# A change to a kernel

A Trainium2 kernel in raw Bass. Each change is traced through the code before it is run; then its result is given, and at the end why.

## The inputs

From the reference program:

~~~python
D_MODEL = 1024
BATCH = 1
SEQ = 256
DEPTH = 2
CHUNK = 64
N_MIXERS = 2
POOL_WINDOWS = (2, 4, 8, 16)
N_POOL_GROUPS = len(POOL_WINDOWS)
POOL_GROUP_DIM = D_MODEL // N_POOL_GROUPS
HEAD_DIM = 64
N_HEADS = D_MODEL // HEAD_DIM
Q_BLOCK = 128
D_FF_DENSE = ((8 * D_MODEL // 3 + 127) // 128) * 128
N_EXPERTS = 8
TOP_K = 2
D_FF_EXPERT = 7 * D_MODEL // 2
RMS_EPS = 1e-6
N_POOL_LAYERS = (DEPTH + 1) // 2
N_ATTN_LAYERS = DEPTH // 2
N_DENSE_LAYERS = (DEPTH + 1) // 2
N_MOE_LAYERS = DEPTH // 2
NEG_INF = -1e30
kernel_name = "hybrid_pool_fox_moe_trunk"
_drawn_inputs = setup_inputs
def setup_inputs(seed: int = 0) -> dict:
    key = jax.random.key(seed)
    ks = jax.random.split(key, 16)
    D, H = D_MODEL, N_HEADS
    def nrm(k, shape, fan_in):
        return jax.random.normal(k, shape, jnp.float32) * (fan_in ** -0.5)
    x = jax.random.normal(ks[0], (BATCH, SEQ, D), jnp.float32)
    norm_g = 1.0 + 0.05 * jax.random.normal(ks[1], (DEPTH, 4, D), jnp.float32)
    pool_w = nrm(ks[2], (N_POOL_LAYERS, N_POOL_GROUPS, POOL_GROUP_DIM, POOL_GROUP_DIM), POOL_GROUP_DIM)
    pool_scale = 1.0 + 0.1 * jax.random.normal(ks[3], (N_POOL_LAYERS, D), jnp.float32)
    attn_w_in = nrm(ks[4], (N_ATTN_LAYERS, D, 3 * D + H), D)
    attn_b_f = 3.0 + 0.5 * jax.random.normal(ks[5], (N_ATTN_LAYERS, H), jnp.float32)
    attn_w_out = nrm(ks[6], (N_ATTN_LAYERS, D, D), D)
    ffn_w_gate = nrm(ks[7], (N_DENSE_LAYERS, D, D_FF_DENSE), D)
    ffn_w_up = nrm(ks[8], (N_DENSE_LAYERS, D, D_FF_DENSE), D)
    ffn_w_down = nrm(ks[9], (N_DENSE_LAYERS, D_FF_DENSE, D), D_FF_DENSE)
    moe_w_router = nrm(ks[10], (N_MOE_LAYERS, D, N_EXPERTS), D)
    moe_w_gate = nrm(ks[11], (N_MOE_LAYERS, N_EXPERTS, D, D_FF_EXPERT), D)
    moe_w_up = nrm(ks[12], (N_MOE_LAYERS, N_EXPERTS, D, D_FF_EXPERT), D)
    moe_w_down = nrm(ks[13], (N_MOE_LAYERS, N_EXPERTS, D_FF_EXPERT, D), D_FF_EXPERT)
    return {"x": x, "norm_g": norm_g, "pool_w": pool_w, "pool_scale": pool_scale,
            "attn_w_in": attn_w_in, "attn_b_f": attn_b_f, "attn_w_out": attn_w_out,
            "ffn_w_gate": ffn_w_gate, "ffn_w_up": ffn_w_up, "ffn_w_down": ffn_w_down,
            "moe_w_router": moe_w_router, "moe_w_gate": moe_w_gate,
            "moe_w_up": moe_w_up, "moe_w_down": moe_w_down}
def setup_inputs(seed=0):
    import zlib
    import numpy as np
    out = dict(_drawn_inputs(seed))
    spreads = {}
    factors = {}
    for name, (base, spread) in spreads.items():
        noise = np.random.default_rng([zlib.crc32(name.encode()), seed]).standard_normal(out[name].shape)
        drawn = base * np.exp(spread * noise) if base else spread * noise
        out[name] = __import__('jax').numpy.asarray(drawn.astype(out[name].dtype))
    for name, factor in factors.items():
        out[name] = (out[name] * factor).astype(out[name].dtype)
    return out
~~~

## The kernel

This version passes the check below. Parts that the changes do not touch are left out, as marked.

~~~python
from contextlib import ExitStack, nullcontext
import numpy as np
import concourse.bass as bass
from concourse import mybir
P = 128
D = 1024
KB = D // P
T = 256
TB = T // P
HALF = 512
POOL_WINDOWS = (2, 4, 8, 16)
POOL_G = len(POOL_WINDOWS)
# ... lines 13 to 20 left out
E = 8
F_EXP = 3584
N_EG = F_EXP // HALF
# ... lines 24 to 34 left out
ROUND_UNITS = 6 * N_EG
PAIRS = E // 2
X_PAIRS = 4
# ... lines 38 to 45 left out
LAST_YG = 10
# ... lines 47 to 60 left out
    for tb in range(TB):
# ... lines 62 to 65 left out
    for tb in range(TB):
# ... lines 67 to 74 left out
    for tb in range(TB):
# ... lines 76 to 83 left out
def is_pair(p, n):
    return isinstance(p, int) and p == n
# ... lines 86 to 89 left out
def trunk(nc, x_d, norm_g, pool_w, pool_scale, w_in, b_f, w_out, ffn_gate, ffn_up, ffn_down,
# ... lines 91 to 98 left out
    with ExitStack() as ctx:
        def sb(name, shape, dt=f32):
            return ctx.enter_context(nc.sbuf_tensor(name, shape, dt))
        def sem(name):
            return ctx.enter_context(nc.semaphore(name))
        with nc.sbuf_tensor("order", [P, 8], f32) as order, nc.sbuf_tensor("order_i", [P, 8], u32) as order_i:
# ... lines 105 to 108 left out
        root_t = sb("root_t", [P, 8, TB])
        rstd = sb("rstd", [P, 8, TB])
        gain_t6 = sb("gain_t6", [P, KB])
        bf = sb("bf", [H, 1])
        with nc.sbuf_tensor("raw_lo", [P, RAW_SLOTS, UNIT], f32r) as raw_lo:
# ... lines 114 to 117 left out
        xn = sb("xn", [P, TB, D])
        with nc.sbuf_tensor("x_t", [P, KB, T], f32) as x_t:
            pass
        with nc.sbuf_tensor("h_e", [P, 2, KB, P], f32r) as h_e:
            pass
        h_hi = sb("h_hi", [P, KB, T], f32r)
        with nc.sbuf_tensor("raw_h", [P, UNIT], f32) as raw_h:
            pass
        with nc.sbuf_tensor("raw_h_lo", [P, UNIT], f32r) as raw_h_lo:
            pass
        with nc.sbuf_tensor("pool_y", [P, TB, D], f32) as pool_y:
            pass
        h_lo = sb("h_lo", [P, KB, T], f32r)
        with nc.sbuf_tensor("o_hi", [P, KB, T], f32r) as o_hi:
            pass
        y = sb("y", [P, TB, D])
        with nc.sbuf_tensor("gain", [P, 2, D], f32) as gain:
# ... lines 135 to 141 left out
        with nc.sbuf_tensor("aT_b2", [P, HALF], f32) as aT_b2:
# ... lines 143 to 145 left out
        with nc.sbuf_tensor("small_w", [P, KB, H + E], f32) as small_w:
# ... lines 147 to 152 left out
        with nc.sbuf_tensor("bands", [P, POOL_G, 3 * P], f32) as bands, \
                nc.sbuf_tensor("scale", [P, D], f32) as scale:
            pass
        with ExitStack() as attn:
            def sa(name, shape, dt=f32):
                return attn.enter_context(nc.sbuf_tensor(name, shape, dt))
            with nc.sbuf_tensor("w_hi_q", [P, UNIT], f32r) as w_hi_q:
# ... lines 160 to 172 left out
            with nc.sbuf_tensor("w_hi_h", [P, UNIT], f32r) as w_hi_h:
                pass
            head_row = sa("head_row", [LO_ROW + H, H, P], f32r)
            with nc.sbuf_tensor("silu_w", [P, HALF], f32) as silu_w, nc.sbuf_tensor("act_w", [P, HALF], f32) as act_w, \
                    nc.sbuf_tensor("aT_hi_w", [P, HALF], f32r) as aT_hi_w, \
                    nc.sbuf_tensor("aT_lo_w", [P, HALF], f32r) as aT_lo_w:
                pass
            with nc.sbuf_tensor("h_whole", [P, KB, T], f32) as h_whole:
                pass
            o_lo = sa("o_lo", [P, KB, T], f32r)
            with nc.sbuf_tensor("norm_rows", [KB, P], f32) as norm_rows, nc.sbuf_tensor("ident8", [KB, KB], f32) as ident8:
                pass
            with nc.sbuf_tensor("w_hi_v", [P, UNIT], f32r) as w_hi_v:
# ... lines 186 to 189 left out
        ye = sb("ye", [P, D])
# ... lines 191 to 213 left out
        with nc.sbuf_tensor("raw_extra_lo", [P, EXTRA_SLOTS - 1, UNIT], f32r) as raw_extra_lo:
            pass
        raw_extra = sb("raw_extra", [P, EXTRA_SLOTS - 1, UNIT])
        bank = [ctx.enter_context(nc.psum_tensor(f"bank{i}", [P, HALF], f32)) for i in range(8)]
# ... lines 218 to 223 left out
        def last_out(tb, half):
            return bank[(3, 5, 6, 7)[2 * tb + half]][:, :]
# ... lines 226 to 229 left out
        b_used = sem("b_used")
# ... lines 231 to 253 left out
        sqrt_done = sem("sqrt_done")
        gain_in = [sem("gain_in0"), sem("gain_in1")]
        out_in = sem("out_in")
        sq_done = sem("sq_done")
# ... lines 258 to 264 left out
        yg_done = sem("yg_done")
        x_done = sem("x_done")
# ... lines 267 to 299 left out
        pairs_done = sem("pairs_done")
        gates_done = sem("gates_done")
        rank_copied = sem("rank_copied")
        sel_done = sem("sel_done")
        gT_psum = sem("gT_psum")
        gT_done = sem("gT_done")
        he_psum = sem("he_psum")
        he_hi_done = sem("he_hi_done")
        he_lo_done = sem("he_lo_done")
        ye_act = sem("ye_act")
        ye_dve = sem("ye_dve")
        sc_psum = sem("sc_psum")
        acc_done = sem("acc_done")
        last_psum = sem("last_psum")
        down_half = sem("down_half")
        sel_ready = sem("sel_ready")
        pool_step = sem("pool_step")
        landed, on_slot = [], [0] * RAW_SLOTS
        for u in range(MOE_U0):
# ... lines 319 to 329 left out
        def of_a(j):
            return j if j < ROUND_UNITS else j + ROUND_UNITS
# ... lines 332 to 384 left out
        def b_cols(s):
            return D if s < N_BG - 1 else HALF
        def j_gate_b(s):
            return ROUND_UNITS + (0, 8, 20, 32)[s]
        def j_up_b(s):
            return ROUND_UNITS + (4, 12, 24, 34)[s]
        def j_down_b(s):
            return ROUND_UNITS + (16, 28, 36, 40)[s]
        def used_b(p, j):
            return p * (2 * ROUND_UNITS) + 2 * (j - ROUND_UNITS + 1)
        def sq_at(n, tb):
            if n == 0:
                return tb + 1
            if n == 7:
                return 20 + 2 * tb + 2
            before, pre = 2 + 6 * ((n - 1) // 2), n % 2 == 0
            if n < 3 or n > 4:
                return before + (4 + tb + 1 if pre else 2 * tb + 2)
            return before + 3 * tb + (3 if pre else 2)
# ... lines 404 to 412 left out
            return t[:, 4 * (b % 2):4 * (b % 2) + 4, (b // 2) * P:(b // 2 + 1) * P]
        def h_at(phase, b):
            return tb_of(b) + 1 if phase == 1 else 2 + 4 * (phase - 2) + b + 1
        def tb_of(b):
            return b // 2
        def input_bank(phase, b):
# ... lines 419 to 424 stand in the diff
            def rows(w, first, blocks, col, n):
                return w[first * P:(first + blocks) * P, col:col + n].rearrange("(b p) n -> p b n", p=P)
            def row_pairs(w, first):
                return w[first * P:(first + 2) * P, :].rearrange("(p b) n -> p (b n)", b=2)[:, None, :]
            def load(u, src, n):
                if u >= RAW_SLOTS:
                    sp.wait_ge(unit_used, u - RAW_SLOTS + 1)
                sp.dma_start(part(raw, u % RAW_SLOTS, n), src).then_inc(raw_in[u % RAW_SLOTS], 16)
            for tb in range(TB):
                sp.dma_start(x[:, tb, :], x_d[0, tb * P:(tb + 1) * P, :]).then_inc(x_in[tb], 16)
            sp.dma_start(bands[:, :, :], bands_d).then_inc(bands_in, 16)
            load(0, pool_w[0].rearrange("g (b p) n -> p (g b) n", p=P), FG)
            sp.dma_start(scale[:, :], pool_scale.to_broadcast([P, D])).then_inc(scale_in, 16)
            sp.dma_start(gain[:, 1, :], norm_g[0, 1:2, :].to_broadcast([P, D])).then_inc(pool_gain_in, 16)
            sp.dma_start(consts[:, :], consts_d).then_inc(consts_in, 16)
            sp.dma_start(gain_t[:, :], norm_g[0, 2, :].rearrange("(k p) -> p k", p=P),
# ... lines 441 to 443 left out
            sp.dma_start(small_w[:, :, 0:H],
                         w_in[0, :, 3 * D:3 * D + H].rearrange("(k p) n -> p k n", p=P)).then_inc(small_in, 16)
            sp.dma_start(small_w[:, :, H:H + E],
                         w_router[0].rearrange("(k p) n -> p k n", p=P)).then_inc(small_in, 16)
            sp.dma_start(gain_t6[:, :], norm_g[1, 2, :].rearrange("(k p) -> p k", p=P),
                         allow_slow_non_contiguous=True).then_inc(small_in, 16)
            sp.dma_start(bf[:, :], b_f.rearrange("o h -> h o")).then_inc(small_in, 16)
            for s in range(1, N_FS):
# ... lines 452 to 455 left out
                for i in range(units_f(s - 1)):
                    load(u_down(s - 1) + i, rows(ffn_down[0], f_block(s - 1) + 2 * i, 2, 0, D), D)
            for i in range(2):
                load(u_down(LAST_FS) + i, rows(ffn_down[0], f_block(LAST_FS) + 2 * i, 2, 0, D), D)
            for i in range(4):
                load(V_U0 + i, rows(w_in[0], 4 * (i % 2), 4, 2 * D + (i // 2) * HALF, HALF), HALF)
            for j in range(H // 2):
                u = QK_U0 + j
                sp.wait_ge(unit_used, u - RAW_SLOTS + 1)
                for i in range(2):
                    sp.dma_start(part(raw, u % RAW_SLOTS, T)[:, :, i * P:(i + 1) * P],
                                 rows(w_in[0], 0, KB, i * D + j * P, P)).then_inc(raw_in[u % RAW_SLOTS], 16)
            for i in range(4):
                load(OUT_U0 + i, rows(w_out[0], 2 * i, 2, 0, D), D)
            def matrix(w, e):
                return w[0, bass.ds(e, 1), :, :].rearrange("a k n -> (a k) n")
            def raw_free(p, j):
                pair, at = divmod(j, PAIR_UNITS)
                if at < ROUND_UNITS:
                    sp.wait_ge(unit_used, p * ROUND_UNITS + (pair * ROUND_UNITS + MOE_U0 + at + 1))
                else:
                    sp.wait_ge(b_used, p * (2 * ROUND_UNITS) + (pair * 2 * ROUND_UNITS + used_b(0, at)))
            def load_e(p, j, src, n):
# ... lines 479 to 481 left out
                elif EXPERT_RING[j] < RAW_SLOTS:
                    sp.wait_ge(unit_used, MOE_U0 - RAW_SLOTS + EXPERT_RING[j] + 1)
                else:
                    sp.wait_ge(*[(unit_used, OUT_U0), (unit_used, OUT_U0 + 1), (unit_used, MOE_U0), (x_done, 6),
                                 (x_done, 6)][EXPERT_RING[j] - RAW_SLOTS])
                sp.dma_start(blocks_of(raw_slot(s), n), src).then_inc(raw_in[s], 16)
            def expert_a(p, e, ahead=0):
                at = ahead * 2 * ROUND_UNITS
                gate_e, up_e, down_e = matrix(moe_gate, e), matrix(moe_up, e), matrix(moe_down, e)
                for s in range(-1, N_BG):
                    if s < N_BG - 1:
                        n, blocks = b_cols(s + 1), KB // units_b(s + 1)
                        for u in range(units_b(s + 1)):
                            load_e(p, at + j_gate(s + 1) + u, rows(gate_e, blocks * u, blocks, (s + 1) * D, n), n)
# ... lines 496 to 498 left out
                    if s < N_BG - 1:
                        for u in range(units_b(s + 1)):
                            load_e(p, at + j_up(s + 1) + u, rows(up_e, blocks * u, blocks, (s + 1) * D, n), n)
# ... lines 502 to 504 left out
            def expert_b(p, e):
                gate_e, up_e, down_e = matrix(moe_gate, e), matrix(moe_up, e), matrix(moe_down, e)
                for s in range(-1, N_BG):
                    if s < N_BG - 1:
                        n, blocks = b_cols(s + 1), KB // units_b(s + 1)
                        for u in range(units_b(s + 1)):
                            load_e(p, j_gate_b(s + 1) + u, rows(gate_e, blocks * u, blocks, (s + 1) * D, n), n)
                        for u in range(units_b(s + 1)):
                            load_e(p, j_up_b(s + 1) + u, rows(up_e, blocks * u, blocks, (s + 1) * D, n), n)
# ... lines 514 to 516 left out
            def of_table(at):
                return sp.value_load(rtab_i[0:1, bass.ds(at, 1)], min_val=0, max_val=E - 1)
            expert_a(0, 0)
            sp.wait_ge(rtab_done, 1)
            pairs = sp.value_load(rtab_i[0:1, 0:1], min_val=PAIRS, max_val=PAIRS + X_PAIRS)
            with sp.Fori(0, pairs) as p:
# ... lines 523 to 534 stand in the diff
                sc.wait_ge(raw_in[source], arrived)
                if used is not None:
                    sc.wait_ge(unit_used, used)
                nc.scalar.activation(to, raw_slot(source), ACT.Copy).then_inc(hi_ready, 1)
            def hi(u):
                split_hi(hi_slot(u), slot_of(u), landed[u], hi_free(u))
            def squares(n, tb):
                if n:
                    sc.wait_ge(x_done, n - 2 + tb + 1)
                if n == 6 and tb == 1:
                    sc.wait_ge(x_front, 1)
                    sc.wait_ge(sq_done, sq_at(6, 0))
                nc.scalar.activation(ye[:, :] if n == 6 else xn[:, tb, :], x[:, tb, :], ACT.Square,
                                     accum_out=sums[:, n, tb, 0:1]).then_inc(sq_done, 1)
            def post_squares(n, tb, source, ready, squared, after=None):
                sc.wait_ge(*ready)
                for half in range(2):
                    if half == 1 and after is not None:
                        sc.wait_ge(yg_done, after)
                    nc.scalar.activation(squared(tb, half), source(tb, half), ACT.Square,
                                         accum_out=sums[:, n, tb, half:half + 1]).then_inc(sq_done, 1)
            def in_xn(tb, half):
                return xn[:, tb, half * HALF:(half + 1) * HALF]
# ... lines 558 to 561 left out
            def input_hi(phase, blocks=range(TB)):
                for b in [2 * tb + i for tb in blocks for i in range(2)]:
                    sc.wait_ge(tr_done, 4 * phase + b + 1)
                    nc.scalar.activation(input_part(h_hi, phase, b), bank_blocks(phase, b),
                                         ACT.Copy).then_inc(h_hi_done, 1)
            def gained(k, columns, tb):
                return nc.scalar.activation(h_whole[:, k, tb * P:(tb + 1) * P], columns, ACT.Copy, scale=gain_t[:, k:k + 1])
            def pooled_squares(tb):
                for half in range(2):
                    sc.wait_ge(y_done, 2 * tb + half + 1)
                    nc.scalar.activation(in_v(tb, half), in_y(tb, half), ACT.Square,
                                         accum_out=sums[:, 1, tb, half:half + 1]).then_inc(sq_done, 1)
            def dense_hi(tb):
# ... lines 575 to 577 left out
                tok = slice(tb * P, (tb + 1) * P)
                nc.scalar.activation(h_hi[:, :, tok], h_whole[:, :, tok], ACT.Copy).then_inc(h_hi_done, 1)
# ... lines 580 to 586 left out
            for half in range(2):
                cols = slice(half * HALF, (half + 1) * HALF)
                nc.scalar.activation(xn[:, 0, cols], x[:, 0, cols], ACT.Copy, scale=rstd[:, 0, 0:1]).then_inc(xn_half, 1)
# ... lines 590 to 593 left out
            for b in (2, 3):
                sc.wait_ge(tr_done, b + 1)
                for i in range(4):
                    k = 4 * (b - 2) + i
                    step = nc.scalar.activation(h_whole[:, k, P:T], bank[b][:, i * P:(i + 1) * P], ACT.Copy,
# ... lines 599 to 620 left out
            nc.scalar.activation(wf2[:, :, 0:H], small_w[:, :, 0:H], ACT.Copy).then_inc(small_hi, 1)
            def silu_dense(s, tb):
# ... lines 623 to 631 left out
                else:
                    nc.scalar.activation(silu_d[tb][:, :], bank[tb][:, :], ACT.Silu,
                                         scale=rstd[:, 2, tb:tb + 1]).then_inc(silu_done, 1)
            def aT_high(to, q):
                sc.wait_ge(aT_psum, q)
                nc.scalar.activation(to[:, :], bank[2][:, :], ACT.Copy).then_inc(aT_hi_done, 1)
            def aT_high_dense(s, tb):
# ... lines 639 to 644 left out
                nc.scalar.activation(aT_dense(s, tb)[0][:, :], bank[2 + tb][:, :], ACT.Copy).then_inc(aT_hi_done, 1)
# ... lines 646 to 680 left out
            for half in range(2):
                sc.wait_ge(unit_used, V_U0 + half + 3)
                for tb in range(TB):
                    nc.scalar.activation(v[:, tb, half * HALF:(half + 1) * HALF], bank[4 + 2 * tb + half][:, :],
                                         ACT.Copy).then_inc(v_done, 1)
                if half == 0:
                    hi(QK_U0 + 1)
            def pT_copy(j):
                for i in range(2):
# ... lines 690 to 692 left out
                    nc.scalar.activation(pT[:, i, :], bank[4 + i][:, 0:3 * P], ACT.Copy).then_inc(pT_done, 1)
            def out_hi(j):
                sc.wait_ge(o_psum, j + 1)
                nc.scalar.activation(o_hi[:, j, :], bank[6][:, 0:T], ACT.Copy).then_inc(o_hi_done, 1)
            for j in range(H // 2):
# ... lines 698 to 701 left out
                nc.scalar.activation(qk[:, 0:T], bank[0][:, 0:T], ACT.Copy, scale=HD ** -0.5).then_inc(q_done, 1)
# ... lines 703 to 719 left out
            nc.scalar.activation(root_t[:, 6, 1:2], root_t[:, 7, 0:1], ACT.Sqrt).then_inc(sqrt_done, 1)
            post_squares(5, 0, attn_out, (y0_psum, 3), in_xn, after=7)
            for half in range(2):
                sc.wait_ge(*((out_half, 1), (unit_used, MOE_U0))[half])
                nc.scalar.activation(in_xn(1, half), attn_out(1, half), ACT.Square,
                                     accum_out=sums[:, 5, 1, half:half + 1]).then_inc(sq_done, 1)
                if half == 0:
                    sc.wait_ge(sq_done, sq_at(5, 1) - 1)
                    nc.scalar.activation(root_t[:, 6, 0:1], sums[:, 5, 1, 0:1], ACT.Copy, scale=1.0 / D,
                                         bias=EPS).then_inc(mean_done, 1)
            sc.wait_ge(mean_done, 1)
            sc.wait_ge(sq_done, sq_at(5, 1))
            nc.scalar.activation(root_t[:, 5, 0:1], sums[:, 5, 1, 1:2], ACT.Sqrt, scale=1.0 / D,
                                 bias=root_t[:, 6, 0:1]).then_inc(sqrt_done, 1)
            def residual_copied(tb):
                for b in (2 * tb, 2 * tb + 1):
                    sc.wait_ge(tr_done, 4 * 3 + b + 1)
                    nc.scalar.activation(input_part(x_t, 3, b), bank_blocks(3, b), ACT.Copy).then_inc(x_t_done, 1)
# ... lines 738 to 740 left out
            sc.wait_ge(sq_done, sq_at(6, 1))
            sc.wait_ge(x_done, 6)
            nc.scalar.activation(root_t[:, 5, :], sums[:, 6, :, 0], ACT.Sqrt, scale=1.0 / D,
                                 bias=root_t[:, 7, 0:1]).then_inc(sqrt_done, 1)
            for j in range(1, 3):
                hi(MOE_U0 + j)
            def he_hi(p, ahead=0):
                for i in range(2):
                    sc.wait_ge(he_psum, p * 3 + (3 * ahead + i + 1))
                    nc.scalar.activation(h_e[:, 0, 4 * i:4 * i + 4, :], bank_blocks(3, 6 + i),
                                         ACT.Copy).then_inc(he_hi_done, 1)
# ... lines 752 to 755 left out
            nc.scalar.activation(root_t[:, 7, 1:2], consts[:, C_ONES:C_ONES + 1], ACT.Silu)
            pairs = [None]
            def pair(p):
                def hi_e(j):
                    split_hi(w_hi[:, (MOE_U0 + j) % SPLIT_SLOTS, :], moe_slot(of_a(j)), moe_landed(p, of_a(j)),
                             p * ROUND_UNITS + (MOE_U0 + j - SPLIT_SLOTS + 1))
                def used(j):
                    return p * ROUND_UNITS + (MOE_U0 + j + 1)
# ... lines 764 to 782 left out
                for s in range(N_BG):
                    hi_to(min(before_transpose(s) + 2, ROUND_UNITS - 1))
                    aT_high_a(s, 0)
                    if s == 1:
                        sc.wait_ge(gT_psum, p * 2 + 1)
                        nc.scalar.activation(gselT[:, :], bank[3][:, 0:T], ACT.Copy).then_inc(gT_done, 1)
                    if s < N_BG - 1:
                        hi_to(last_gate(s + 1) + 2)
                        silu_halves(s + 1)
                        hi_to(j_down(s, 0) + 3)
                        aT_high_a(s, 1)
                sc.wait_ge(he_psum, p * 3 + 3)
                nc.scalar.activation(h_b[:, :, :], bank[6][:, :].rearrange("p (k c) -> p k c", c=CAP_B),
                                     ACT.Copy).then_inc(h_b_done, 1)
                sc.wait_ge(unit_used, used(ROUND_UNITS - 1))
                nc.scalar.activation(ye[:, 0:HALF], bank[4][:, :], ACT.Copy).then_inc(ye_act, 1)
                for s in range(N_BG):
                    n = b_cols(s) // 2
                    sc.wait_ge(b_used, used_b(p, j_gate_b(s) + units_b(s) - 1))
                    sc.wait_ge(act_done, q0 + (N_EG + s))
                    nc.scalar.activation(silu[:, 0:n], bank[0][:, 0:n], ACT.Silu).then_inc(silu_done, 1)
                    if s == 0:
                        sc.wait_ge(gT_psum, p * 2 + 2)
                        nc.scalar.activation(gselT[:, :], bank[3][:, 0:T], ACT.Copy).then_inc(gT_done, 1)
                if is_pair(p, PAIRS - 1):
                    sc.wait_ge(pairs_done, 1)
                    pairs[0] = pair_count(sc, rtab_i)
                with pair_follows(sc, p, pairs):
# ... lines 811 to 818 stand in the diff
            for p in range(PAIRS):
                pair(p)
# ... lines 821 to 833 stand in the diff
            nc.scalar.activation(root_t[:, 5, :], root_t[:, 0, :], ACT.Sqrt).then_inc(sqrt_done, 1)
        @block.vector
        def _(ve):
            steps = [0]
            def link(ins):
                steps[0] += 1
# ... lines 840 to 847 left out
            def lo_half(u, half):
                cols = slice(half * (UNIT // 2), (half + 1) * (UNIT // 2))
# ... lines 850 to 854 left out
            def root(n, first, blocks=1):
                m, m4, r, t, p = (root_t[:, i, first:first + blocks] for i in range(5))
                total = sums[:, n, first:first + blocks, 0]
                ve.wait_ge(sq_done, sq_at(n, first + blocks - 1))
                if n % 2:
                    link(nc.vector.tensor_tensor(total, total, sums[:, n, first:first + blocks, 1], ALU.add))
                nc.vector.tensor_scalar(m4, total, 0.25 / D, 0.25 * EPS, ALU.mult, ALU.add)
                link(nc.vector.tensor_scalar(m, total, 1.0 / D, EPS, ALU.mult, ALU.add))
                link(nc.vector.tensor_scalar(r.bitcast(i32), m.bitcast(i32), -0.5, float(0x5F3759DF),
                                             ALU.mult, ALU.add))
                for scaled, op in ((m, "newton"), (m4, None)):
                    if blocks == 1:
# ... lines 867 to 873 left out
                link(nc.vector.tensor_tensor(p, p, t, ALU.mult))
                last = nc.vector.scalar_tensor_tensor(rstd[:, n, first:first + blocks], p, -15.0 / 16, r,
                                                      ALU.add, ALU.mult)
                if n == 2:
                    last.then_inc(rstd_done, 1)
                elif n == 0 and first == 0:
                    last.then_inc(first_rstd, 1)
                else:
                    link(last)
            def quick_root(n, first, blocks, sqrt_at, mean=False):
                m, half_m, r, t, s = (root_t[:, i, first * (blocks > 1):first * (blocks > 1) + blocks] for i in (0, 1, 2, 3, 5))
                total = sums[:, n, first:first + blocks, 0]
                ve.wait_ge(sq_done, sq_at(n, first + blocks - 1))
                if n % 2:
                    link(nc.vector.tensor_tensor(total, total, sums[:, n, first:first + blocks, 1], ALU.add))
                if mean:
                    nc.vector.tensor_scalar(m, total, 1.0 / D, EPS, ALU.mult, ALU.add).then_inc(mean_done, 1)
                link(nc.vector.tensor_scalar(half_m, total, -0.5 / D, -0.5 * EPS, ALU.mult, ALU.add))
                ve.wait_ge(sqrt_done, sqrt_at)
                link(nc.vector.reciprocal(r, s))
                if blocks == 1:
                    link(nc.vector.scalar_tensor_tensor(t, r, half_m, r, ALU.mult, ALU.mult))
                else:
                    link(nc.vector.tensor_tensor(t, r, r, ALU.mult))
                    link(nc.vector.tensor_tensor(t, t, half_m, ALU.mult))
                link(nc.vector.scalar_tensor_tensor(rstd[:, n, first:first + blocks], t, 1.5, r, ALU.add, ALU.mult))
            def gain_landed(n):
                ve.wait_ge(gain_in[n % 2], 16 * (n // 2 - (1 if n % 2 == 0 else 0)))
            def norm_x(n, tb):
                gain_landed(n)
                nc.vector.scalar_tensor_tensor(xn[:, tb, :], x[:, tb, :], rstd[:, n, tb:tb + 1],
                                               gain[:, n % 2, :], ALU.mult, ALU.mult).then_inc(xn_done, 1)
            def add_normed(n, tb, scaled):
                nc.vector.scalar_tensor_tensor(x[:, tb, :], scaled[:, tb, :], rstd[:, n, tb:tb + 1], x[:, tb, :],
                                               ALU.mult, ALU.add).then_inc(x_done, 1)
            def scale_bank(n, tb, to, source, ready, beside):
# ... lines 910 to 912 left out
                else:
                    ve.wait_ge(sq_done, sq_at(n, tb))
                for half in (1, 0):
                    cols = slice(half * HALF, (half + 1) * HALF)
                    if beside and half == 0:
                        ve.wait_ge(sq_done, sq_at(n, tb) - 1)
                    nc.vector.tensor_tensor(to[:, tb, cols], source(tb, half), gain[:, n % 2, cols],
                                            ALU.mult).then_inc(yg_done, 1)
                yg[0] += 2
            def scaled_ready():
                ve.wait_ge(yg_done, yg[0])
            yg = [0]
            def input_lo(phase, blocks=range(TB)):
                for b in [2 * tb + i for tb in blocks for i in range(2)]:
# ... lines 927 to 931 left out
            nc.vector.memset(root_t[:, 7, 0:1], EPS).then_inc(eps_done, 1)
            def add_halves(tb):
                for half in range(2):
                    cols = slice(half * HALF, (half + 1) * HALF)
                    nc.vector.scalar_tensor_tensor(x[:, tb, cols], pool_y[:, tb, cols], rstd[:, 1, tb:tb + 1], x[:, tb, cols],
                                                   ALU.mult, ALU.add).then_inc((x_half, x_done)[half], 1)
            def dense_lo(tb):
                ve.wait_ge(h_hi_done, h_at(1, 2 * tb))
                tok = slice(tb * P, (tb + 1) * P)
# ... lines 941 to 952 left out
            for half in range(2):
                cols = slice(half * HALF, (half + 1) * HALF)
                nc.vector.tensor_scalar(xn[:, 1, cols], x[:, 1, cols], rstd[:, 0, 1:2], None, ALU.mult).then_inc(xn_half1, 1)
            def pooled(tb):
                for half in range(2):
                    ve.wait_ge(*((pool_psum, tb + 1), ((y0_psum, 1), (unit_used, 1))[tb])[half])
                    cols = slice(half * HALF, (half + 1) * HALF)
# ... lines 960 to 964 left out
                    step = nc.vector.tensor_tensor(pool_y[:, tb, cols], y[:, tb, cols], gain[:, 1, cols], ALU.mult)
                step.then_inc(yg_done, 1)
# ... lines 967 to 1114 left out
            tie, key, place, small, base, cap, big, incl, more, shift, first = (ctab[:, i, :] for i in range(11))
# ... lines 1116 to 1127 left out
            def scaled_half(half):
                cols = slice(half * HALF, (half + 1) * HALF)
                ve.wait_ge(sq_done, sq_at(5, 1) - 1 + half)
                nc.vector.tensor_tensor(v[:, 1, cols], attn_out(1, half), gain[:, 1, cols],
                                        ALU.mult).then_inc(yg_done, 1)
                yg[0] += 1
            def added_half(half):
                cols = slice(half * HALF, (half + 1) * HALF)
                scaled_ready()
                nc.vector.scalar_tensor_tensor(x[:, 1, cols], v[:, 1, cols], rstd[:, 5, 1:2], x[:, 1, cols], ALU.mult,
                                               ALU.add).then_inc((x_front, x_done)[half], 1)
# ... lines 1139 to 1150 left out
            nc.vector.tensor_tensor(xn[:, 1, :], x[:, 1, :], gain[:, 0, :], ALU.mult).then_inc(xn_done, 1)
            nc.vector.tensor_tensor(xn[:, 0, HALF:D], x[:, 0, HALF:D], gain[:, 0, HALF:D], ALU.mult).then_inc(xn_done, 1)
# ... lines 1153 to 1186 left out
            def shares():
# ... lines 1188 to 1193 left out
                link(nc.vector.tensor_scalar(small, place, float(PAIRS), None, ALU.is_ge))
            def shares_rest():
                link(nc.vector.tensor_scalar(cap, small, float(CAP_B - CAP), float(CAP), ALU.mult, ALU.add))
                link(nc.vector.scalar_tensor_tensor(base, small, float(CAP - PAIRS * (CAP + CAP_B)), base,
# ... lines 1198 to 1200 left out
                nc.vector.tensor_scalar(rtab_i[:, 0:1], incl[0:1, E - 1:E], float(PAIRS), None,
# ... lines 1202 to 1207 left out
            def order_table():
# ... lines 1209 to 1213 left out
                nc.vector.tensor_copy(rtab_i[:, 1:1 + PAIRS], order_i[0:1, 0:PAIRS])
                nc.vector.tensor_scalar(rtab_i[:, 1 + PAIRS:1 + PAIRS + X_PAIRS], rtab[:, :], float(E - 1), None, ALU.min)
                nc.vector.tensor_copy(rtab_i[:, 1 + PAIRS + X_PAIRS:1 + 2 * PAIRS + X_PAIRS],
                                      order_i[0:1, PAIRS:2 * PAIRS]).then_inc(rtab_done, 1)
            pairs = [None]
            def pair(p):
                def lo_e(j):
                    split_lo(w_hi[:, (MOE_U0 + j) % SPLIT_SLOTS, :], moe_slot(of_a(j)),
                             p * ROUND_UNITS + (MOE_U0 + j + 1 - WHOLE_UNITS))
                def used(j):
                    return p * ROUND_UNITS + (MOE_U0 + j + 1)
                def accumulate(scattered):
                    for tb in range(TB):
                        for half in range(2):
                            cols = slice(half * HALF, (half + 1) * HALF)
# ... lines 1229 to 1244 left out
                if is_pair(p, 0):
# ... lines 1246 to 1252 left out
                for s in range(N_BG):
                    lo_to(min(before_transpose(s) + 2, ROUND_UNITS - 1))
                    aT_low(p * N_EG + (N_FG + 2 * s + 1))
                    if is_pair(p, 0) and s == 0:
# ... lines 1257 to 1262 left out
                ve.wait_ge(unit_used, used(ROUND_UNITS - 1))
                nc.vector.tensor_copy(ye[:, HALF:D], bank[5][:, :]).then_inc(ye_dve, 1)
                ve.wait_ge(acc_done, p * 8 + 2)
                accumulate(p * 8)
                for s in range(N_BG):
                    n = b_cols(s) // 2
                    ve.wait_ge(silu_done, q0 + (N_EG + s + 1))
                    ve.wait_ge(b_used, used_b(p, j_up_b(s) + units_b(s) - 1))
                    ve.wait_ge(aT_psum, q0 + (N_EG + s))
                    nc.vector.tensor_tensor(act[:, 0:n], silu[:, 0:n], bank[1][:, 0:n], ALU.mult).then_inc(act_done, 1)
                    ve.wait_ge(aT_psum, q0 + (N_EG + s + 1))
                    if s > 1:
                        ve.wait_ge(b_used, used_b(p, j_down_b(s - 2) + units_b(s - 2) - 1))
# ... lines 1276 to 1281 stand in the diff
                    lo_e(ROUND_UNITS + 1)
                    lo_e(ROUND_UNITS + 2)
                    ve.wait_ge(acc_done, p * 8 + 6)
                    accumulate(p * 8 + 4)
                with pair_follows(ve, p, pairs):
                    lo_e(ROUND_UNITS + 3)
            for p in range(PAIRS):
                pair(p)
            with ve.If(pairs[0] > PAIRS):
                with ve.Fori(PAIRS, pairs[0]) as p:
                    pair(p)
# ... lines 1293 to 1313 stand in the diff
            def three(out, a_hi, a_lo, b_hi, b_lo, first, last):
                mm(out, a_hi, b_hi, start=first, stop=False)
                mm(out, a_hi, b_lo, start=False, stop=False)
                return mm(out, a_lo, b_hi, start=False, stop=last)
            def keep_warm(n, source=ident, to=bank[0]):
                for _ in range(n):
# ... lines 1320 to 1323 left out
            def input_transposed(phase, tb):
                if phase > 1:
                    pe.wait_ge(xn_done, 2 * (phase - 2) + tb + 1)
                source = x if phase == 1 else xn
                for i in range(2):
                    if phase == 1:
                        pe.wait_ge((x_half, x_done)[i], tb + 1)
# ... lines 1331 to 1341 left out
            def pooled_band(tb, k, source):
                at = tb * P if source == 0 else T
                return mm(bank[2 * tb + k // 4][:, (k % 4) * P:(k % 4 + 1) * P], xn[:, source, k * P:(k + 1) * P],
# ... lines 1345 to 1357 left out
            def pool_mixed(tb, groups):
                tok = slice(tb * P, (tb + 1) * P)
# ... lines 1360 to 1381 left out
            def ffn_first(u, to, tb, blocks):
                weights_u = part(raw, u, FG)
                tok = slice(tb * P, (tb + 1) * P)
                for k in blocks:
# ... lines 1386 to 1576 left out
            def residual_transposed(tb):
                for i in range(2):
                    if tb == 1:
                        keep_warm(WARM[2 + 2 * i])
                    pe.wait_ge(*((x_done, 5), (x_done, 5), (x_front, 1), (x_done, 6))[2 * tb + i])
# ... lines 1582 to 1619 left out
            def weights_e(p, j, n):
                s = (MOE_U0 + j) % SPLIT_SLOTS
                pe.wait_ge(lo_ready, p * ROUND_UNITS + (MOE_U0 + j + 1 - WHOLE_UNITS))
                return part(w_hi, s, n), blocks_of(lo_slot(moe_slot(of_a(j))), n)
            def expert_in(p, j, s, banks, units, tokens=None):
                n = b_cols(s)
                for u in units:
                    if tokens is not None and u in (0, 2):
                        pe.wait_ge(he_lo_done, tokens + u // 2)
                    hi, lo = weights_e(p, j + u, n)
                    for i in range(UNIT // n):
                        k = u * (UNIT // n) + i
                        for h in range(halves_a(s)):
                            cols = slice(h * HALF, (h + 1) * HALF)
# ... lines 1634 to 1639 left out
            pairs = [None]
            def pair(p):
# ... lines 1642 to 1645 left out
                def in_b(j, s, to):
                    units, n = units_b(s), b_cols(s) // 2
                    for u in range(units):
                        w = raw_b(j + u, 2 * n)
                        for i in range(KB // units):
                            k = u * (KB // units) + i
                            for t in range(2):
                                step = mm(to[t * CAP_B:(t + 1) * CAP_B, 0:n], h_b[:, k, :], w[:, i, t * n:(t + 1) * n],
                                          start=(k == 0), stop=(k == KB - 1))
                                if i == KB // units - 1:
                                    step.then_inc(b_used, 1)
                def down_b(s, some=None):
                    units = units_b(s)
                    for u in some or range(units):
                        w = raw_b(j_down_b(s) + u, D)
                        for i in range(2):
                            g, m = divmod(2 * u + i, units)
                            for t in range(2):
# ... lines 1664 to 1667 left out
                                if i == 1:
                                    step.then_inc(b_used, 1)
# ... lines 1670 to 1683 left out
                def down_a(s, h):
                    pe.wait_ge(aT_lo_done, q0 + (2 * s + h + 1))
                    for i in range(2):
                        hi, lo = weights_e(p, j_down(s, h) + i, D)
                        for half in range(2):
                            cols = slice(half * HALF, (half + 1) * HALF)
                            for f in range(2):
                                blk = slice((2 * i + f) * P, (2 * i + f + 1) * P)
# ... lines 1692 to 1710 left out
                    expert_in(p, j_up(s + 1), s + 1, up_bank, range(units))
                    down_a(s, 1)
                act_halves(N_BG - 1, 0)
                gather(p * 2 + 3, CAP_B)
                down_a(N_BG - 1, 0)
                pe.wait_ge(silu_done, q0 + N_EG)
                pe.wait_ge(h_b_done, p + 1)
# ... lines 1718 to 1724 stand in the diff
                        mm(bank[4 + 2 * tb + half][:, :], gselT[:, tb * P:(tb + 1) * P],
                           ye[:, half * HALF:(half + 1) * HALF], start=True, stop=True).then_inc(sc_psum, 1)
                in_b(j_up_b(0), 0, bank[1])
                gates_transposed(p * 2 + 2)
                def act_transposed(s):
                    pe.wait_ge(act_done, q0 + (N_EG + s + 1))
# ... lines 1731 to 1734 left out
                def old_sums():
                    pe.wait_ge(gT_done, p * 2 + 2)
                    for tb in range(TB):
                        for half in range(2):
                            cols = slice(half * HALF, (half + 1) * HALF)
                            mm(last_out(tb, half), ident, y[:, tb, cols], start=True, stop=False)
                if is_pair(p, PAIRS - 1):
                    pe.wait_ge(pairs_done, 1)
                    pairs[0] = pair_count(pe, rtab_i)
                for s in range(N_BG - 1):
                    if s == N_BG - 2 and pairs[0] is not None:
                        with pe.If(pairs[0] < p + 2):
# ... lines 1747 to 1757 left out
                act_transposed(N_BG - 1)
                down_b(N_BG - 2, range(2, 4))
                with pair_follows(pe, p, pairs):
                    gather(p * 2 + 4, CAP)
                pe.wait_ge(aT_lo_done, q0 + ELEMENTWISE)
                down_b(N_BG - 1)
                with pair_follows(pe, p, pairs):
# ... lines 1765 to 1770 stand in the diff
                            rows_t = slice(half * CAP_B, (half + 1) * CAP_B)
                            mm(bank[4 + 2 * tb + half][:, :], gselT[rows_t, tb * P:(tb + 1) * P], ye[rows_t, 0:HALF],
                               start=True, stop=True).then_inc(sc_psum, 1)
            for p in range(PAIRS):
                pair(p)
            with pe.If(pairs[0] > PAIRS):
# ... lines 1777 to 1782 stand in the diff
                    rows_t = slice(half * CAP_B, (half + 1) * CAP_B)
                    mm(last_out(tb, half), gselT[rows_t, tb * P:(tb + 1) * P], ye[rows_t, 0:HALF], start=False,
                       stop=True).then_inc(last_psum, 1)
        @block.gpsimd
        def _(po):
            free = {3: (x_done, 2), 4: (x_done, 2), 5: (x_done, 4), 6: (xn_done, 2), 7: (he_lo_done, 2)}
            for n in range(3, 8):
                po.wait_ge(*free[n])
                po.dma_start(gain[:, n % 2, :],
                             norm_g[n // 4, n % 4:n % 4 + 1, :].to_broadcast([P, D])).then_inc(gain_in[n % 2], 16)
                if n == 6:
                    po.wait_ge(gain_in[0], 32)
                    po.wait_ge(x_done, 5)
                    nc.gpsimd.tensor_tensor(xn[:, 0, 0:HALF], x[:, 0, 0:HALF], gain[:, 0, 0:HALF],
# ... lines 1797 to 1807 left out
            nc.gpsimd.tensor_scalar(shift, more, float(CAP + CAP_B), float(PAIRS * (CAP + CAP_B)), ALU.mult,
# ... lines 1809 to 1836 left out
            for tb in range(TB):
                for i, to in enumerate((gsel, sel2)):
# ... lines 1839 to 1842 left out
            for tb in range(TB):
                for i, to in enumerate((gsel, sel2)):
# ... lines 1845 to 1851 left out
            pairs = po.value_load(rtab_i[0:1, 0:1], min_val=PAIRS, max_val=PAIRS + X_PAIRS)
            factor = rstd[:, 6, :, None].to_broadcast([P, TB, P])
            with po.Fori(0, pairs) as p:
# ... lines 1855 to 1897 left out
~~~

## The check

Each version is built for the chip and then run in the instruction-level simulator with its race detector on. The run must end, and the outputs must be finite and agree with the reference within bounds. A version can fail by a data race, a semaphore race, a deadlock, NaN or inf, wrong values, a read of memory that it has not written, or a refusal by the build. The simulator fills memory that was never written with NaN and refuses most reads of bytes that still belong to an earlier tile.

## Change 1, to the kernel above

~~~diff
--- before.py
+++ after.py
@@ -419,6 +419,8 @@
             return (3, 7, 1, 2)[b] if phase == 3 and b < 4 else b
         def bank_blocks(phase, b):
             return bank[input_bank(phase, b)][:, :].rearrange("p (b n) -> p b n", n=T if phase == 0 else P)
+        out_parts = [(0, slice(0, 256)), (0, slice(256, 512)), (0, slice(512, 1024)), (1, slice(0, 512)),
+                     (1, slice(512, 1024))]
         block = ctx.enter_context(nc.Block())
         @block.sync
         def _(sp):
@@ -523,12 +525,10 @@
                 expert_b(p, of_table(p + (1 + PAIRS + X_PAIRS)))
                 with sp.If(p < pairs - 1):
                     expert_a(p, of_table(p + 2), 1)
-            for tb in range(TB):
-                for half in range(2):
-                    cols = slice(half * HALF, (half + 1) * HALF)
-                    sp.wait_ge(x_done, 2 * 3 + 2 * tb + half + 1)
-                    sp.dma_start(out_d[0, tb * P:(tb + 1) * P, cols], x[:, tb, cols]).then_inc(out_in, 16)
-            sp.wait_ge(out_in, 16 * 2 * TB)
+            for n, (tb, cols) in enumerate(out_parts):
+                sp.wait_ge(x_done, 2 * 3 + n + 1)
+                sp.dma_start(out_d[0, tb * P:(tb + 1) * P, cols], x[:, tb, cols]).then_inc(out_in, 16)
+            sp.wait_ge(out_in, 16 * len(out_parts))
         @block.scalar
         def _(sc):
             def split_hi(to, source, arrived, used):
@@ -811,8 +811,12 @@
                     hi_e(ROUND_UNITS)
                     he_hi(p, 1)
                     hi_e(ROUND_UNITS + 1)
+                if is_pair(p, PAIRS - 1):
+                    sc.wait_ge(sqrt_done, 3)
+                    nc.scalar.activation(root_t[:, 6, 1:2], root_t[:, 7, 0:1], ACT.Sqrt).then_inc(sqrt_done, 1)
                 sc.wait_ge(b_used, used_b(p, 2 * ROUND_UNITS - 1))
-                nc.scalar.activation(ye[:, 0:HALF], bank[4][:, :], ACT.Copy).then_inc(ye_act, 1)
+                n = HALF // 2 if is_pair(p, PAIRS - 1) else HALF
+                nc.scalar.activation(ye[:, 0:n], bank[4][:, 0:n], ACT.Copy).then_inc(ye_act, 1)
                 with pair_follows(sc, p, pairs):
                     hi_e(ROUND_UNITS + 2)
                     hi_e(ROUND_UNITS + 3)
@@ -821,13 +825,9 @@
             with sc.If(pairs[0] > PAIRS):
                 with sc.Fori(PAIRS, pairs[0]) as p:
                     pair(p)
-            sc.wait_ge(sqrt_done, 3)
-            nc.scalar.activation(root_t[:, 6, 1:2], root_t[:, 7, 0:1], ACT.Sqrt).then_inc(sqrt_done, 1)
             for tb in range(TB):
                 for half in range(2):
                     sc.wait_ge(last_psum, 2 * tb + half + 1)
-                    if half == 1:
-                        sc.wait_ge(yg_done, LAST_YG + 2 * tb + 1)
                     nc.scalar.activation(in_y(tb, half), last_out(tb, half), ACT.Square,
                                          accum_out=sums[:, 7, tb, half:half + 1]).then_inc(sq_done, 1)
             sc.wait_ge(mean_done, 2)
@@ -1276,6 +1276,8 @@
                     nc.vector.tensor_copy(aT_bs[s % 2][:, 0:n], bank[2][:, 0:n]).then_inc(aT_lo_done, 1)
                 if is_pair(p, PAIRS - 1):
                     pairs[0] = pair_count(ve, rtab_i)
+                    ve.wait_ge(b_used, used_b(p, 2 * ROUND_UNITS - 1))
+                    nc.vector.tensor_copy(ye[:, HALF // 2:HALF], bank[4][:, HALF // 2:HALF]).then_inc(ye_dve, 1)
                 with pair_follows(ve, p, pairs):
                     lo_e(ROUND_UNITS)
                     he_lo(p, 1)
@@ -1293,21 +1295,17 @@
             assert yg[0] == LAST_YG
             gain_landed(7)
             for tb in range(TB):
-                for half in (1, 0):
+                for half in range(2):
                     cols = slice(half * HALF, (half + 1) * HALF)
                     ve.wait_ge(last_psum, 2 * tb + half + 1)
-                    if half == 0:
-                        ve.wait_ge(sq_done, sq_at(7, tb) - 1)
                     nc.vector.tensor_tensor(xn[:, tb, cols], last_out(tb, half), gain[:, 1, cols],
                                             ALU.mult).then_inc(yg_done, 1)
             yg[0] += 4
             quick_root(7, 0, TB, 5, True)
             scaled_ready()
-            for tb in range(TB):
-                for half in range(2):
-                    cols = slice(half * HALF, (half + 1) * HALF)
-                    nc.vector.scalar_tensor_tensor(x[:, tb, cols], xn[:, tb, cols], rstd[:, 7, tb:tb + 1],
-                                                   x[:, tb, cols], ALU.mult, ALU.add).then_inc(x_done, 1)
+            for tb, cols in out_parts:
+                nc.vector.scalar_tensor_tensor(x[:, tb, cols], xn[:, tb, cols], rstd[:, 7, tb:tb + 1],
+                                               x[:, tb, cols], ALU.mult, ALU.add).then_inc(x_done, 1)
         @block.tensor
         def _(pe):
             mm = nc.tensor.matmul
@@ -1718,7 +1716,7 @@
                 in_b(j_gate_b(0), 0, bank[0])
                 pe.wait_ge(act_done, q0 + N_EG)
                 pe.wait_ge(ye_act, p * 2 + 1)
-                pe.wait_ge(ye_dve, p + 1)
+                pe.wait_ge(ye_dve, p + (1 if isinstance(p, int) else 2))
                 pe.wait_ge(gT_done, p * 2 + 1)
                 for tb in range(TB):
                     for half in range(2):
@@ -1765,6 +1763,8 @@
                     pe.wait_ge(silu_done, q0 + ELEMENTWISE)
                     expert_in(p, ROUND_UNITS + j_gate(0), 0, gate_bank, range(2), p * 2 + 3)
                     pe.wait_ge(ye_act, p * 2 + 2)
+                    if is_pair(p, PAIRS - 1):
+                        pe.wait_ge(ye_dve, PAIRS + 1)
                     pe.wait_ge(gT_done, p * 2 + 2)
                     for tb in range(TB):
                         for half in range(2):
@@ -1777,6 +1777,7 @@
                 with pe.Fori(PAIRS, pairs[0]) as p:
                     pair(p)
             pe.wait_ge(ye_act, pairs[0] * 2)
+            pe.wait_ge(ye_dve, PAIRS + 1)
             pe.wait_ge(gT_done, pairs[0] * 2)
             for tb in range(TB):
                 for half in range(2):
~~~

### Trace

1. The hunks in order:
 - `out_parts`: five (tb, cols) pairs: tb 0 as 256, 256 and 512 columns, tb 1 as 512 and 512.
 - Sync tail: five stores of `x`, waiting on `x_done` 7..11; `out_in` 80.
 - Scalar `pair`: the Sqrt table warm-up moves into pair 3 (`root_t[:,6,1:2]`, `sqrt_done`), and for pair 3 the `ye` copy shrinks to columns 0:256 of `bank[4]`.
 - Scalar tail: the Sqrt and the `yg_done` wait are removed.
 - Vector pair 3: waits on `b_used`, copies `bank[4]` 256:512 into `ye`, increments `ye_dve`.
 - Vector tail: halves run 0, 1; the `sq_done` wait is removed; final adds go by `out_parts`.
 - Tensor: `ye_dve` waits become `p + 1` for static p and `p + 2` in the loop, plus two waits at `PAIRS + 1`.

2. Output stores. `x_done` stands at 6 before the tail (`2 * 3`). Final adds increment it once per part: 7, 8, 9, 10, 11. Store n waits for `2 * 3 + n + 1`: store 0 for 7 with columns 0:256, store 2 for 9 with 512:1024 of tb 0, store 4 for 11. All 2 × 1024 columns are covered once. `out_in` receives 5 × 16 = 80 and the wait is 80. Closed.

3. Sqrt counts. Three earlier scalar increments give 3: line 719, the n = 5 root, the n = 6 root. Pair 3 waits for `sqrt_done` 3, then makes 4. The final Sqrt makes 5, and `quick_root(7, 0, TB, 5, True)` waits for 5. Could an early 4 release an n = 6 wait too soon? The increment comes after 3 on the same engine, so no wait at 3 or less is affected. The `if is_pair` stands outside `pair_follows`, so it runs whether `pairs` is 4 or more. `root_t[:,6,1:2]` is not among the slices 0, 1, 2, 3, 5 that `quick_root` uses; the input `root_t[:,7,0:1]` is EPS, set at the vector start. A Silu in a later dynamic pair changes the table set, which costs a load only: the Trainium skill (ScalarE: Activation LUTs) says the back end puts a load before each activation that needs one, and Copy is in every set.

4. `ye_dve` counts. The A copy increments once per pair: 1, 2, 3, 4. Pair 3 then adds one: 5. PE in pair 3 waits for `p + 1` = 4, met by the A copy. With p = 4 in the loop PE waits for 6, and the vector A copy of pair 4 makes 6. With p = 7 it waits for 9, and the copies make 5 + 4 = 9. The tail wait of 5 is the pair 3 B copy when `pairs` is 4, and is already met otherwise. Closed.

5. `b_used` value: `used_b(3, 83)` = 3·84 + 2·(83 − 42 + 1) = 336, the last count of pair 3. Scalar and vector both wait for it, so `down_b` has finished in `bank[4]`. The A scatter that reads the old `ye` was issued by PE before these matmuls, and the TensorE page states that matmuls complete in program order. So the write of `ye[:,256:512]` is ordered after its readers, and after the scalar A copy through `ye_act`. Closed.

6. Does the vector wait for 336 before `lo_e` and `he_lo` make a cycle? PE must reach `down_b(N_BG - 1)`: before it stand `gather(p * 2 + 4, CAP)` and `aT_lo_done` at `q0 + ELEMENTWISE`. The last `aT_lo_done` increments come from the vector loop above the new wait. Scalar issues `hi_e(42)`, `he_hi`, `hi_e(43)` before its own 336 wait; `hi_e` waits on A units already used and on loads. The printed PE lines before 336 ask for no `he_lo_done` or `lo_ready` of the next pair; those come in `expert_in`, later. The body of `gather` is left out. No cycle is shown.

7. Writers after the new read of `bank[4]`: the next scatter into `bank[4 + ...]` waits for `ye_act` and, in pair 3, `ye_dve` 5. The tail scatter waits for `ye_act` `pairs * 2` and `ye_dve` 5. Both halves of `ye` are written before those matmuls. In pair 4 and later scalar writes all of 0:512 again, and the pair 3 vector write precedes it through the PE wait and `unit_used`. Byte ordering is complete.

8. Are the two readers of `bank[4]` ordered with each other? Scalar: `sc.wait_ge(b_used, used_b(p, 2 * ROUND_UNITS - 1))`, then a read of `bank[4][:, 0:256]` on 128 partitions. Vector: the same value 336, then a read of `bank[4][:, 256:512]` on 128 partitions. Neither waits on the other's `ye_act` or `ye_dve`. With both queues idle at 336, the two start together on one 2 KiB bank in all four quadrants. The Trainium skill (PSUM) says any two engines on one bank × quadrant at once raise `PSUM_COLLISION`, with ScalarE read beside VectorE read and disjoint columns both included. Distinct columns therefore do not close this. One wait could pass late only if an engine lags behind; nothing printed forces that.

9. The tail has the same shape. Before the change, vector took half 1 first and scalar half 0; scalar then waited for `yg_done` `LAST_YG + 2 * tb + 1`, and vector for `sq_done` `sq_at(7, tb) - 1`. For tb 0 that meant bank 3 to scalar, bank 5 to vector, then a swap after each finished. After the change both engines wait for `last_psum` 1 and read bank 3, both for 2 and read bank 5, both for 3 and read bank 6, both for 4 and read bank 7. Four banks have two unordered readers. The retained code for n = 5 still separates them: `scaled_half` waits for `sq_done` `sq_at(5, 1) - 1 + half`, and `post_squares(..., after=7)` waits for `yg_done`.

10. Do the removed waits guard data as well? Scalar writes `in_y` after `last_psum`, when PE's ident matmuls on `y` are complete in order. Vector writes `xn`. `quick_root` waits for `sq_done` 24, and `scaled_ready` waits for all of `yg_done`. The values stay right; only bank exclusion is lost.

11. Weighing. Stores, counts, deadlock and byte hazards close. Not closed: unordered ScalarE and VectorE reads of one PSUM bank, first in pair 3 on `bank[4]`, then on banks 3, 5, 6 and 7. By the chip rule this is a bank conflict. The remaining doubt is whether the detector counts two reads as one; the removed waits had no other purpose, which points to it being counted. The forecast is a PSUM bank conflict reported at the pair 3 `ye` copy, or at the tail's reads of the last banks.

Verdict before the run: it fails with a data race (chance of passing: 39 in 100).

### Result

The version failed with a data race.

~~~text
PsumBankConflict: PSUM bank conflict (core 0): Activation READ(bank4) and the earlier DVE READ(bank4) both use PSUM bank 4, partitions 0-31, and nothing orders them: the earlier instruction is DVE instruction #727 and engine Activation is only synchronized with DVE instructions through #726.
Prior Instruction I-4016 : DVE TensorCopy wait:S[b_used]>=336 out=[dt.float32@ye_set+256:[[1024, 128], [1, 256]]] in=[dt.float32@bank4_set+256:[[512, 128], [1, 256]]]  update:S[ye_dve]++1
Current Instruction I-2122 : ACT Activation wait:S[b_used]>=336 out=[dt.float32@ye_set:[[1024, 128], [1, 256]]] in=[dt.float32@bank4_set:[[512, 128], [1, 256]], 0, 1, 0] func=ActivationFunctionType.Copy  update:S[ye_act]++1
~~~

## Trying a fix

Step 8 found this fault: the message's I-4016 is the vector read of `bank4` from column 256 and I-2122 the scalar read from column 0, both released by `b_used` 336. Step 9 has the same slip in the tail. Each vector read needs a wait for scalar's read of that bank.

~~~diff
--- before.py
+++ after.py
@@ -1278,4 +1278,5 @@
                     pairs[0] = pair_count(ve, rtab_i)
                     ve.wait_ge(b_used, used_b(p, 2 * ROUND_UNITS - 1))
+                    ve.wait_ge(ye_act, p * 2 + 2)
                     nc.vector.tensor_copy(ye[:, HALF // 2:HALF], bank[4][:, HALF // 2:HALF]).then_inc(ye_dve, 1)
                 with pair_follows(ve, p, pairs):
@@ -1299,4 +1300,5 @@
                     cols = slice(half * HALF, (half + 1) * HALF)
                     ve.wait_ge(last_psum, 2 * tb + half + 1)
+                    ve.wait_ge(sq_done, sq_at(7, tb) - 1 + half)
                     nc.vector.tensor_tensor(xn[:, tb, cols], last_out(tb, half), gain[:, 1, cols],
                                             ALU.mult).then_inc(yg_done, 1)
~~~

In pair 3 `ye_act` reaches 8 only when scalar's copy of `bank[4]` is complete. In the tail `sq_done` goes 21, 22, 23, 24 with banks 3, 5, 6, 7, and vector waits for the same numbers. Scalar needs nothing from vector between these reads, so no cycle arises, and no semaphore total changes. The remaining risk is an ordering fault in left-out lines that the first conflict hid; that seems small. Chance of passing: 88 in 100.

The patched version passed the check.

The run confirms that nothing else in the patched version, which was not run on a chip, fails the check. The patch cures the fault: vector waits for scalar's read of `bank[4]` in pair 3 and of each of banks 3, 5, 6 and 7 in the tail. It gives up the overlap of the two halves of pair 3's `ye` copy, though the split stays. The rule asks only that the two reads of a bank be ordered, in either direction; making vector wait for scalar is one choice. No run tested either hunk alone.

## Why change 1 failed

The rule comes from the message and the Trainium skill's PSUM page: two engines must be ordered per bank and quadrant, even for two reads of disjoint columns. Before the change, scalar alone read `bank[4]` here, and in the tail the waits on `yg_done` and `sq_done` kept the two engines apart. A chip would be harmed whenever the reads overlap: the page measured ScalarE-read with VectorE-read as `PSUM_COLLISION`, mostly with wrong data.

The trace in hindsight. The forecast was right. Step 8 decided it. Step 9 found a second place of the same kind, which the patched version also orders; no run reported that place by itself. A slip stands in step 7: under "Writers after the new read of `bank[4]`" it lists "The tail scatter waits for `ye_act`", but that scatter writes `last_out`, banks 3, 5, 6 and 7; it only reads `ye`. Step 10 says "The values stay right; only bank exclusion is lost": that holds for the byte ordering, but on a chip reads that collide mostly return wrong data, so the values would not be safe. Step 3 also misplaces the first Sqrt: by the marker "lines 703 to 719 left out" it stands on line 720, not 719; its count of 3 holds. Step 6 rests partly on the left-out body of `gather`. The result settles step 11's doubt "whether the detector counts two reads as one": it does count them as a conflict.

To carry over. When a change splits one PSUM bank's evacuation between ScalarE and VectorE, or drops waits between their reads, check that a semaphore orders the two engines on each bank and quadrant. Separate columns and a shared producer wait do not order them.
